# A change to a kernel

A Trainium2 kernel in raw Bass. Each change is traced through the code before it is run; then its result is given, and at the end why.

## The inputs

From the reference program:

~~~python
D_MODEL = 1024
BATCH = 1
SEQ = 1024
DEPTH = 1
DEC_BATCH = 8
DEC_SEQ = 1
PAST_LEN = 8192
PAGE_SIZE = 128
N_META = 16
MIX_WIDTH = D_MODEL
CONV_WIDTH = MIX_WIDTH // 2
CONV_K = 3
RWKV_WIDTH = MIX_WIDTH - CONV_WIDTH
RWKV_HEAD = 64
RWKV_HEADS = RWKV_WIDTH // RWKV_HEAD
W_LORA = 32
A_LORA = 32
G_LORA = 96
RW_COLS = 3 * RWKV_WIDTH + W_LORA + A_LORA + G_LORA
IN_COLS = 3 * CONV_WIDTH + RW_COLS
PEER_HEADS = 8
N_KEYS = 128
N_EXPERTS = N_KEYS * N_KEYS
PEER_TOPK = 16
QUERY_DIM = 256
HALF = QUERY_DIM // 2
PEER_BLOCK = 128
LN_EPS = 1e-5
GN_EPS = RWKV_HEAD * 1e-5
ALPHA = (2 * DEPTH) ** 0.25
BETA = (8 * DEPTH) ** -0.25
kernel_name = 'hymba_conv_rwkv7_peer_step'
_drawn_inputs = setup_inputs
def setup_inputs(seed: int = 0) -> dict:
    key = jax.random.key(seed)
    ks = jax.random.split(key, 32)
    f32 = jnp.float32
    nrm = lambda k, shape, s: jax.random.normal(k, shape, f32) * s
    L = DEPTH
    return {
        'x_prompt': nrm(ks[0], (BATCH, SEQ, D_MODEL), 1.0),
        'x_sample': nrm(ks[1], (DEC_BATCH, DEC_SEQ, D_MODEL), 1.0),
        'state_conv': nrm(ks[2], (L, DEC_BATCH, CONV_K - 1, CONV_WIDTH), 0.5),
        'state_shift': nrm(ks[3], (L, DEC_BATCH, D_MODEL), 1.0),
        'state_wkv': nrm(ks[4], (L, DEC_BATCH, RWKV_HEADS, RWKV_HEAD, RWKV_HEAD), 0.3),
        'meta_tokens': nrm(ks[5], (N_META, D_MODEL), 1.0),
        'ln_in_g': 1.0 + nrm(ks[6], (D_MODEL,), 0.02),
        'ln_in_b': nrm(ks[7], (D_MODEL,), 0.02),
        'w_in': nrm(ks[8], (L, D_MODEL, IN_COLS), D_MODEL ** -0.5),
        'conv_w': nrm(ks[9], (L, CONV_K, CONV_WIDTH), CONV_K ** -0.5),
        'mu': jax.random.uniform(ks[10], (L, RW_COLS), f32),
        'w0': jax.random.uniform(ks[11], (L, RWKV_WIDTH), f32, -3.0, 2.0),
        'w_up': nrm(ks[12], (L, W_LORA, RWKV_WIDTH), 0.5 * W_LORA ** -0.5),
        'a0': nrm(ks[13], (L, RWKV_WIDTH), 0.5),
        'a_up': nrm(ks[14], (L, A_LORA, RWKV_WIDTH), A_LORA ** -0.5),
        'g_up': nrm(ks[15], (L, G_LORA, RWKV_WIDTH), G_LORA ** -0.5),
        'k_k': 0.85 + nrm(ks[16], (L, RWKV_WIDTH), 0.05),
        'k_a': 1.0 + nrm(ks[17], (L, RWKV_WIDTH), 0.05),
        'r_k': nrm(ks[18], (L, RWKV_HEADS, RWKV_HEAD), 0.1),
        'gn_g': 1.0 + nrm(ks[19], (L, RWKV_WIDTH), 0.02),
        'gn_b': nrm(ks[20], (L, RWKV_WIDTH), 0.02),
        'w_o': nrm(ks[21], (L, MIX_WIDTH, D_MODEL), BETA * MIX_WIDTH ** -0.5),
        'ln1_g': 1.0 + nrm(ks[22], (L, D_MODEL), 0.02),
        'ln1_b': nrm(ks[23], (L, D_MODEL), 0.02),
        'w_q': nrm(ks[24], (L, D_MODEL, PEER_HEADS * QUERY_DIM), D_MODEL ** -0.5),
        'sub_keys': nrm(ks[25], (L, PEER_HEADS, 2, N_KEYS, HALF), HALF ** -0.5),
        'peer_u': nrm(ks[26], (L, N_EXPERTS, D_MODEL), D_MODEL ** -0.5),
        'peer_v': nrm(ks[27], (L, N_EXPERTS, D_MODEL), BETA),
        'ln2_g': 1.0 + nrm(ks[28], (L, D_MODEL), 0.02),
        'ln2_b': nrm(ks[29], (L, D_MODEL), 0.02),
    }
def setup_inputs(seed=0):
    import zlib
    import numpy as np
    out = dict(_drawn_inputs(seed))
    spreads = {}
    factors = {'k_k': 3.203, 'gn_g': 3.309, 'gn_b': 3.445, 'ln2_g': 2.708, 'ln2_b': 2.929}
    for name, (base, spread) in spreads.items():
        noise = np.random.default_rng([zlib.crc32(name.encode()), seed]).standard_normal(out[name].shape)
        drawn = base * np.exp(spread * noise) if base else spread * noise
        out[name] = __import__('jax').numpy.asarray(drawn.astype(out[name].dtype))
    for name, factor in factors.items():
        out[name] = (out[name] * factor).astype(out[name].dtype)
    return out
~~~

## The kernel

This version passes the check below. Parts that the changes do not touch are left out, as marked.

~~~python
from contextlib import ExitStack
import math
import concourse.bass as bass
from concourse import mybir
F32 = mybir.dt.float32
U32 = mybir.dt.uint32
ALU = mybir.AluOpType
ACT = mybir.ActivationFunctionType
AX_X = mybir.AxisListType.X
P = 128
D = 1024
KT = D // P
# ... lines 13 to 18 left out
HD = 64
# ... lines 20 to 28 left out
CHUNK = 64
# ... lines 30 to 38 left out
TOPK = 16
# ... lines 40 to 42 left out
RING = 8
# ... lines 44 to 53 left out
    def step(ins):
        count[0] += 1
        ins.then_inc(sem, 1)
        eng.wait_ge(sem, count[0])
    return step
def input_phase(nc, t, d):
    ctx = ExitStack()
    with ctx:
        NX = 3
        xrow = ctx.enter_context(nc.sbuf_tensor("xrow", [P, NX, D], F32))
# ... lines 64 to 67 left out
        conv_rows = ctx.enter_context(nc.sbuf_tensor("conv_rows", [2 * NS, CONVW], F32))
        key_rows = ctx.enter_context(nc.sbuf_tensor("key_rows", [N_KEYS, HP, P], F32))
        par_rows = ctx.enter_context(nc.sbuf_tensor("par_rows", [PAR_COLS, P], F32))
        turned = ctx.enter_context(nc.psum_tensor("turned", [P, 2, 512], F32))
        keys_ps = ctx.enter_context(nc.psum_tensor("keys_ps", [P, 2, 4, N_KEYS], F32))
        turned2 = ctx.enter_context(nc.psum_tensor("turned2", [P, 2, 512], F32))
        sem = lambda n: ctx.enter_context(nc.semaphore(n))
        const_loaded, conv_loaded = sem("const_loaded"), sem("conv_loaded")
        x_loaded = [sem(f"x_loaded{i}") for i in range(NX)]
        shift_loaded, ident_done, var_ready, std_ready = sem("shift_loaded"), sem("ident_done"), sem("var_ready"), sem("std_ready")
# ... lines 78 to 118 left out
        def _(pool):
            done = signals(pool)
            done(pool.memset(t.ident[:, :], 0.0), ident_done)
            done(pool.affine_select(out=t.ident[:, :], in_=t.ident[:, :], compare_op=ALU.not_equal, fill=1.0,
# ... lines 123 to 137 left out
        def _(dve):
# ... lines 139 to 141 left out
            def statistics(i):
# ... lines 143 to 148 left out
                dve.tensor_scalar(rstd[0:n, s, :], moments[0:n, s, 1:2], LN_EPS, None, ALU.add).then_inc(var_ready, 1)
            statistics(0)
            for i in range(TILES):
# ... lines 152 to 155 left out
                dve.wait_ge(std_ready, i + 1)
                step(dve.reciprocal(rstd[0:n, s, :], rstd[0:n, s, :]))
# ... lines 158 to 161 left out
        def _(pe):
            pe.wait_ge(ident_done, 5)
            for i in range(TILES):
# ... lines 165 to 168 left out
                for half in range(2):
                    if i >= 1:
                        pe.wait_ge(turned_read, 2 * i - 1 + half)
                    buf = (turned, turned2)[half]
                    for k in range(4):
                        kt = half * 4 + k
                        last = pe.transpose(buf[:, 0, k * P:k * P + n], xrow[0:n, s, kt * P:(kt + 1) * P], t.ident[0:n, 0:n])
                    last.then_inc(turned_ready, 1)
            pe.wait_ge(conv_loaded, 16 * (len(PARAMS) + 3))
            for c in range(4):
                last = pe.transpose(turned[:, 1, c * 16:c * 16 + 16], conv_rows[:, c * P:(c + 1) * P], t.ident[0:16, 0:16])
            pe.transpose(turned[:, 1, 64:64 + PAR_COLS], par_rows[:, :], t.ident[0:PAR_COLS, 0:PAR_COLS]).then_inc(turned_ready, 1)
            pe.wait_ge(keys_loaded, 16)
            for g in range(HP // 4):
                if g >= 2:
                    pe.wait_ge(keys_read, g - 1)
                for n in range(4):
                    last = pe.transpose(keys_ps[:, g % 2, n, :], key_rows[:, 4 * g + n, :], t.ident[:, :])
                last.then_inc(keys_turned, 1)
        @block.scalar
        def _(act):
            act_chain = ctx.enter_context(nc.semaphore("in_act_chain"))
            def root(i):
                s, n = i % NX, rows[i]
                act.wait_ge(var_ready, i + 1)
                act.activation(rstd[0:n, s, :], rstd[0:n, s, :], ACT.Sqrt).then_inc(std_ready, 1)
            root(0)
            for i in range(TILES):
# ... lines 197 to 200 left out
                for half in range(2):
                    buf = (turned, turned2)[half]
                    act.wait_ge(turned_ready, 2 * i + 1 + half)
                    act.activation(t.hT[:, half * 4:half * 4 + 4, c0:c0 + n],
                                   buf[:, 0, :].rearrange("p (k n) -> p k n", k=4)[:, :, 0:n], ACT.Copy).then_inc(turned_read, 1)
            act.wait_ge(turned_ready, 2 * TILES + 1)
            act.activation(t.par[:, :], turned[:, 1, 64:64 + PAR_COLS], ACT.Copy).then_inc(act_chain, 1)
            act.activation(t.conv_state[:, :, :], turned[:, 1, 0:64].rearrange("p (c n) -> p c n", c=4), ACT.Copy).then_inc(act_chain, 1)
            act.wait_ge(act_chain, 2)
            for g in range(HP // 4):
                act.wait_ge(keys_turned, g + 1)
                act.activation(t.keysT[:, 4 * g:4 * g + 4, :], keys_ps[:, g % 2, :, :], ACT.Copy).then_inc(keys_read, 1)
def project_phase(nc, t, d):
    ctx = ExitStack()
    with ctx:
        sb = lambda n, s: ctx.enter_context(nc.sbuf_tensor(n, s, F32))
        sem = lambda n: ctx.enter_context(nc.semaphore(n))
        NW = 3
# ... lines 219 to 232 left out
        jobs_ps = [ctx.enter_context(nc.psum_tensor(f"job_ps{i}", [P, 3, 512], F32)) for i in range(2)]
# ... lines 234 to 248 left out
        def param(n, c):
            return t.par[:, PARAMS.index(n) * PAIRS + c:PARAMS.index(n) * PAIRS + c + 1]
# ... lines 251 to 284 left out
        def _(pe):
            for i, (kind, c, c0, m) in enumerate(jobs):
                if i >= 2:
                    pe.wait_ge(job_read[i % 2], i // 2)
                if c0 is not None:
                    n = streamed.index(i)
                    pe.wait_ge(w_loaded[n % NW], 16 * (n // NW + 1))
                    for k in range(KT):
                        for a in range(3):
                            last = pe.matmul(jobs_ps[i % 2][0:m, a, 0:COLS3], w_ring[:, n % NW, k, 0:m],
                                             t.hT[:, k, a * COLS3:(a + 1) * COLS3], start=(k == 0), stop=(k == KT - 1))
                else:
# ... lines 297 to 299 left out
                    else:
# ... lines 301 to 304 left out
                        rows = slice(0, W_LORA) if kind == "w" else slice(W_LORA, 2 * W_LORA)
                        lhsT, rhs = lora_up[rows, c * P:(c + 1) * P], lora_wa[rows, :]
                    for a in range(3):
                        last = pe.matmul(jobs_ps[i % 2][:, a, 0:COLS3], lhsT, rhs[:, a * COLS3:(a + 1) * COLS3],
                                         start=True, stop=True)
                last.then_inc(job_done, 1)
        @block.scalar
        def _(act):
            done = signals(act)
            done(act.activation(t.samp[:, 5, 0:1, 0], t.ident[:, 0:1], ACT.Copy), act_chain)
            for i, (kind, c, _, m) in enumerate(jobs):
                if i in in_raw:
# ... lines 317 to 320 left out
                    done(act.activation(three(raw[0:m, n % 2, :]), ps(i, m), ACT.Sqrt if kind == "norm" else ACT.Copy), raw_ready)
# ... lines 322 to 328 left out
                elif kind == "w":
# ... lines 330 to 335 left out
                    act.activation(t.samp[:, 5, :, c], sig[:, 0:NS], ACT.Exp, scale=-LOG_DECAY).then_inc(act_chain, 1)
# ... lines 337 to 346 left out
                elif kind == "norm":
                    act.wait_ge(csig_ready, c + 1)
                    act.activation(p_inv[:, :], csig[:, :], ACT.Exp, scale=LOG_DECAY).then_inc(p_inv_ready, 1)
                    act.activation(sig[:, :], sig[:, :], ACT.Exp, scale=-LOG_DECAY).then_inc(p_prev_ready, 1)
                    act.wait_ge(p_inv_ready, c + 1)
                    act.activation(csig[:, :], csig[:, :], ACT.Exp, scale=-LOG_DECAY).then_inc(p_cum_ready, 1)
        @block.vector
        def _(dve):
# ... lines 355 to 368 left out
            for i, (kind, c, _, m) in enumerate(jobs):
# ... lines 370 to 397 left out
                elif kind == "norm":
                    dve.wait_ge(raw_ready, in_raw.index(i) + 1)
                    step(dve.tensor_scalar(p, p, 1e-12, None, ALU.max))
                    step(dve.reciprocal(p, p))
# ... lines 402 to 420 left out
class Stages:
    def __init__(self, sem, names):
        self.sem, self.names = sem, names
# ... lines 424 to 426 left out
    def done_by(self, ins, name):
        assert self.names[self.emitted % len(self.names)] == name, name
        self.emitted += 1
        ins.then_inc(self.sem, 1)
    def wait(self, eng, turn, *steps):
        steps = [(x, 0) if isinstance(x, str) else x for x in steps]
        eng.wait_ge(self.sem, turn * len(self.names) + max((1 - back) * len(self.names) + self.names.index(name) + 1
                                                         for name, back in steps))
PICK_STEPS = 16
def pick_step(dve, i, val, idx, k, best, neg_max, expert):
    sq = [P, TOPK, TOPK]
    flat, flat2 = k.sums[:].rearrange("p a b -> p (a b)"), k.sums2[:].rearrange("p a b -> p (a b)")
    if i == 0:
        return dve.tensor_tensor(k.sums[:], val[:, 0, :].unsqueeze(2).broadcast_to(sq), val[:, 1, :].unsqueeze(1).broadcast_to(sq), ALU.add)
# ... lines 441 to 450 left out
    if i == 6:
        return dve.tensor_single_scalar(k.half[:, 0, :], k.place[:, :], 4, ALU.logical_shift_right)
    if i == 7:
        return dve.tensor_single_scalar(k.half[:, 1, :], k.place[:, :], TOPK - 1, ALU.bitwise_and)
    if i in (8, 11):
        return dve.tensor_tensor(k.sums[:], k.half[:, i // 11, :].unsqueeze(2).broadcast_to(sq), k.iota[:, :].unsqueeze(1).broadcast_to(sq), ALU.is_equal)
    if i in (9, 12):
        return dve.tensor_tensor(k.sums[:], k.sums[:], idx[:, i // 12, :].unsqueeze(1).broadcast_to(sq), ALU.mult)
    if i in (10, 13):
        return dve.tensor_reduce(k.number[:, i // 13, :], k.sums[:], AX_X, ALU.add)
# ... lines 461 to 464 left out
def pick_experts(dve, step, rows, val, idx, k, best, expert):
    n = slice(0, rows)
    sq = [rows, TOPK, TOPK]
    step(dve.tensor_tensor(k.sums[n], val[n, 0, :].unsqueeze(2).broadcast_to(sq), val[n, 1, :].unsqueeze(1).broadcast_to(sq), ALU.add))
    flat, flat2 = k.sums[n].rearrange("p a b -> p (a b)"), k.sums2[n].rearrange("p a b -> p (a b)")
# ... lines 470 to 474 left out
    step(dve.tensor_single_scalar(k.half[n, 0, :], k.place[n, :], 4, ALU.logical_shift_right))
    step(dve.tensor_single_scalar(k.half[n, 1, :], k.place[n, :], TOPK - 1, ALU.bitwise_and))
    for j in range(2):
        step(dve.tensor_tensor(k.sums[n], k.half[n, j, :].unsqueeze(2).broadcast_to(sq), k.iota[n, :].unsqueeze(1).broadcast_to(sq), ALU.is_equal))
        step(dve.tensor_tensor(k.sums[n], k.sums[n], idx[n, j, :].unsqueeze(1).broadcast_to(sq), ALU.mult))
        step(dve.tensor_reduce(k.number[n, j, :], k.sums[n], AX_X, ALU.add))
    return dve.scalar_tensor_tensor(out=expert[n, :], in0=k.number[n, 0, :], scalar=float(N_KEYS), in1=k.number[n, 1, :],
                                    op0=ALU.mult, op1=ALU.add)
def pick_tiles(nc, ctx, name):
    k = Tiles()
    k.sums = ctx.enter_context(nc.sbuf_tensor(name + "_sums", [P, TOPK, TOPK], F32))
    k.sums2 = ctx.enter_context(nc.sbuf_tensor(name + "_sums2", [P, TOPK, TOPK], F32))
    k.place = ctx.enter_context(nc.sbuf_tensor(name + "_place", [P, TOPK], U32))
    k.half = ctx.enter_context(nc.sbuf_tensor(name + "_half", [P, 2, TOPK], U32))
# ... lines 489 to 493 left out
class Stages:
    def __init__(self, sem, names):
        self.sem, self.names = sem, names
        self.emitted = 0
    def start(self, eng):
        eng.sem_inc(self.sem, len(self.names))
    def at(self, name):
        assert self.names[self.emitted % len(self.names)] == name, name
        self.emitted += 1
        return self.sem
    def value(self, turn, *steps):
        steps = [(x, 0) if isinstance(x, str) else x for x in steps]
        return turn * len(self.names) + max((1 - back) * len(self.names) + self.names.index(name) + 1 for name, back in steps)
def steady_phase(nc, t, d):
    ctx = ExitStack()
    with ctx:
        sb = lambda n, s, dt=F32: ctx.enter_context(nc.sbuf_tensor(n, s, dt))
        sem = lambda n: ctx.enter_context(nc.semaphore(n))
        H = PEER_HEADS
# ... lines 513 to 518 stand in the diff
        diag = sb("diag", [P, RING, P])
        idx = sb("idx", [P, 4, TOPK], U32)
        best, neg_max = sb("head_best", [P, 2, TOPK]), sb("neg_max", [P, 2, 1])
        ex, total = sb("head_ex", [P, 2, TOPK]), sb("head_total", [P, 2, 1])
        hu, act_v = sb("hu", [P, 2, TOPK]), sb("act_v", [P, 2, TOPK])
        res, y = sb("res", [P, D]), sb("y_rows", [P, D])
        ln2_gb, ln1_gb = sb("ln2_gb", [P, 2, D]), sb("ln1_gb", [P, 2, D])
        stats, moments, rstd = sb("ep_stats", [P, 12]), sb("ep_moments", [P, 2]), sb("ep_rstd", [P, 1])
        ops = sb("ops", [P, 5, PAIRS, P])
        al2, be2, ka2, rh2, vt2 = (ops[:, j] for j in range(5))
        o = sb("wkv_o", [P, PAIRS, P])
        yc, lora = sb("yc_block", [P, PAIRS, P]), sb("lora_block", [G_LORA, P])
        tile = lambda n: sb(n, [P, PAIRS, CHUNK])
        ud, ue, nd, r_, q_ = (tile(n) for n in ("ud", "ue", "nd", "r_", "q_"))
        shared = sb("front_shared", [P, 6, PAIRS, CHUNK])
        g_ka, g_br, g_kr, be_t, ka_t, v_t = (shared[:, i] for i in range(6))
        rk, square, gn_std = (shared[:, 2 * i:2 * i + 2].rearrange("p a c n -> p (a c n)").rearrange("p (c n) -> p c n", c=PAIRS) for i in range(3))
        u2, n2, u4, n4, u8, n8 = (tile(n) for n in ("u2", "n2", "u4", "n4", "u8", "n8"))
        mt, m_, m2, xx, sa = u2, n2, u4, n4, u8
# ... lines 538 to 558 left out
        samp_rows, samp_vecs, samp_sa = diag[0:R, 0:2, :], per_head(diag[0:BH, 2:5, :]), diag[0:BH, 5, 0:HD]
# ... lines 560 to 562 left out
        assert EACH == RING
        samp_top = flat(ops[:, 0]).rearrange("p (j h a k) -> p j h a k", j=2, h=H, a=2)
        samp_val, samp_place = samp_top[:, 0], samp_top[:, 1]
        samp_best, samp_ex, samp_total = (ops[0:NS, 1, i, :].rearrange("p (h k) -> p h k", h=H) for i in range(3))
        samp_total = samp_total[:, :, 0:1]
        samp_expert = sb("samp_expert", [NS, H, TOPK], U32)
        samp_idx, samp_gate, samp_hu = sb("samp_idx", [P, EACH], U32), sb("samp_gate", [P, EACH]), sb("samp_hu", [P, EACH])
        by_token = sb("by_token", [P, NS])
        y_samp, x_samp = w_o[0:NS, 0, :], w_o[:, 1, :]
        SAMPLE_HEADS = {(5, 2): 0, (5, 7): 1, (5, 12): 2, (6, 2): 3, (6, 7): 4, (6, 12): 5, (7, 1): 6, (7, 3): 7}
        out_ps = ctx.enter_context(nc.psum_tensor("ep_ps", [P, 2, 512], F32))
        front_ps = ctx.enter_context(nc.psum_tensor("front_ps", [P, 4, 512], F32))
        bank = [front_ps[:, i, :] for i in range(4)]
        wide_ps = front_ps[:, 0:2, :]
        x_ps = ctx.enter_context(nc.psum_tensor("x_ps", [P, 2, 512], F32))
        x = flat(x_ps[:, :, :])
        u_landed = [sem(f"u_landed{s}") for s in range(RING)]
        v_landed = [sem(f"v_landed{s}") for s in range(RING)]
        wq_loaded = [sem(f"wq_loaded{s}") for s in range(NW)]
        consts, const_loaded, ops_loaded, h_loaded = sem("st_consts"), sem("st_const_loaded"), sem("ops_loaded"), sem("h_loaded")
# ... lines 583 to 590 stand in the diff
        state_loaded, vecs_loaded, rows_stored, samp_stored = (
            sem("samp_state_loaded"), sem("samp_vecs_loaded"), sem("samp_rows_stored"), sem("samp_stored"))
        samp_turned, samp_copied, samp_chain = sem("samp_turned"), sem("samp_copied"), sem("samp_chain")
        SAMP_STEPS = 20
        conv_w_loaded = [sem(f"conv_w_loaded{i}") for i in range(N_CONV_W)]
        conv_done, conv_read, cg_ready, conv_chain, conv_y_ready = (
            sem("conv_done"), sem("conv_read"), sem("cg_ready"), sem("conv_chain"), sem("conv_y_ready"))
        conv_stored = [sem("conv_stored0"), sem("conv_stored1")]
        samp_diff, samp_exp, samp_picked, samp_idx_stored, samp_idx_loaded, x_samp_loaded = (
            sem("samp_diff"), sem("samp_exp"), sem("samp_picked"), sem("samp_idx_stored"), sem("samp_idx_loaded"), sem("x_samp_loaded"))
        samp_gelu, samp_var, samp_std, y_samp_ready, y_samp_stored, samp_end = (
            sem("samp_gelu"), sem("samp_var"), sem("samp_std"), sem("y_samp_ready"), sem("y_samp_stored"), sem("samp_end"))
        HALVES = [["U", "N", "BT", "U2", "N2", "KA", "R1", "U4", "Q1", "N4", "KT", "R2", "U8", "Q2", "N8"],
                  ["VT", "R3", "Q3", "BR", "MT", "M", "KR", "M2", "Z1", "X", "Z", "SA", "S", "O"]]
        PRODUCTS = HALVES[0] + HALVES[1]
        products = Stages(sem("wkv_products"), PRODUCTS)
        copies = Stages(sem("wkv_copies"), ["be_t", "u2", "n2", "u4", "n4", "ka_t", "u8", "n8", "v_t", "mt", "m", "m2", "xx", "sa", "o"])
        vectors = Stages(sem("wkv_vectors"), ["ud", "r", "nd", "q", "ue", "g_ka", "r1", "q1", "r2", "q2", "r3", "q3", "g_br", "g_kr",
# ... lines 609 to 615 left out
        front_pe = Stages(sem("front_pe"), ["mean", "bonus", "gate", "var", "mix", "turned"]
# ... lines 617 to 632 left out
        assert FRONT_END <= (H - 1) * TOPK + TOPK - 4
        assert SCORE_SLOTS[1] + TOP_LAG < 6 * TOPK and SCORE_SLOTS[3] + TOP_LAG < 7 * TOPK
# ... lines 635 to 649 left out
        def over_turns(eng, a_turn, finish):
# ... lines 651 to 656 left out
            a_turn(0, 0, None, sums=False)
# ... lines 658 to 662 left out
            a_turn(TBLOCKS * H, 0, None, dots_left=False)
# ... lines 664 to 668 left out
        def before_turns(chunk_step, conv_slot, slot):
# ... lines 670 to 678 left out
            assert n > CONV_SLOTS
# ... lines 680 to 700 left out
        def _(sp):
# ... lines 702 to 704 left out
            def load_half(half):
                cols = slice(half * CHUNK, (half + 1) * CHUNK)
                for j in range(5):
                    sp.dma_start(ops[:, j, :, cols], d["op_blocks"][0, :, j, :, cols]).then_inc(ops_loaded, 16)
# ... lines 709 to 775 left out
            sp.sem_inc(y_free, 1)
# ... lines 777 to 781 left out
            def store_y(b):
                sp.wait_ge(y_ready, b + 1)
                sp.sem_inc(waited_sp, 1)
                sp.dma_start(d["y_prompt"][0, bass.ds(b * P, P), :], y[:, :]).then_inc(y_stored, 16)
                sp.wait_ge(y_stored, b * 16 + 16)
                sp.sem_inc(waited_sp, 1)
                sp.sem_inc(y_free, 1)
# ... lines 789 to 831 left out
        def _(pool):
# ... lines 833 to 859 left out
            assert n_consts[0] == N_CONSTS, n_consts
# ... lines 861 to 886 left out
            for s in range(RING):
                gather(pool, u[:, s, :], d["peer_u"][0], idx[:, 0, s:s + 1]).then_inc(u_landed[s], 16)
            def a_turn(turn, n, nb, sums=True, dots_left=True, new_block=None, old_block=None):
                last = n == H - 1 and ending(turn)
                for s in range(TOPK):
                    own = s + RING < TOPK
                    row = (s + RING) % TOPK
                    if dots_left:
                        if row == 0 and not last:
# ... lines 896 to 898 left out
                        pool.wait_ge(dots, turn * TOPK + s + 1)
                        pool.sem_inc(waited_pool, 1)
                        index = samp_idx[:, row:row + 1] if last and not own else idx[:, (n if own else n + 1) % 4, row:row + 1]
                        gather(pool, u[:, s % RING, :], d["peer_u"][0], index).then_inc(u_landed[s % RING], 16)
                    if sums or not own:
                        pool.wait_ge(v_used, turn * TOPK + s - RING + 1)
                        pool.sem_inc(waited_pool, 1)
                        index = idx[:, (n - 1 if own else n) % 4, row:row + 1] if own or dots_left else samp_idx[:, row:row + 1]
                        gather(pool, v[:, s % RING, :], d["peer_v"][0], index).then_inc(v_landed[s % RING], 16)
            over_turns(pool, a_turn, lambda b: None)
        @block.tensor
        def _(pe):
            def chunk_step(ci, name, dst):
                al, be, ka, rh, vt = (x[:, :, dst:dst + CHUNK] for x in (al2, be2, ka2, rh2, vt2))
                def product(name, pairs, V=(), A=()):
# ... lines 914 to 923 left out
                    for c in range(PAIRS):
                        for head in range(2):
                            rows = slice(head * HD, (head + 1) * HD)
                            for n, (a, b) in enumerate(pairs):
                                last = pe.matmul(ps(name)[rows, c, :], a[rows, c, :], b[rows, :] if b is eye else b[rows, c, :],
                                                 start=(n == 0), stop=(n == len(pairs) - 1))
                    last.then_inc(products.at(name), 1)
# ... lines 931 to 943 left out
            def norm_slot(nb, s, rows):
# ... lines 945 to 954 left out
                elif s == 2:
# ... lines 956 to 959 left out
                    for c in range(PAIRS):
                        last = pe.matmul(bank[2][:, c * P:(c + 1) * P], g_up[:, c * P:(c + 1) * P], lora[:, :], start=True, stop=True)
                    last.then_inc(front_pe.at("gate"), 1)
# ... lines 963 to 966 left out
                elif s in MIX_AT:
# ... lines 968 to 975 left out
                    for half in range(2):
                        last = pe.matmul(wide_ps[0:rows, half, :], y_in[:, 0:rows], w_o[:, kt, half * 512:(half + 1) * 512],
                                         start=(kt == 0), stop=(kt == KT - 1))
                    if kt == KT - 1:
                        last.then_inc(front_pe.at("mix"), 1)
            def turn_h1(nb, rows):
                pe.wait_ge(front_dve.sem, front_dve.value(nb, "h1"))
                pe.sem_inc(waited_pe, 1)
                for kt in range(KT):
                    last = pe.transpose(bank[kt // 4][:, (kt % 4) * P:(kt % 4) * P + rows], h[0:rows, kt * P:(kt + 1) * P],
                                        t.ident[0:rows, 0:rows])
                last.then_inc(front_pe.at("turned"), 1)
            def query(nb, j, rows):
# ... lines 989 to 991 left out
                for kt in range(KT):
                    last = pe.matmul(bank[2 + j % 2][:, 0:rows], w_q[:, j % NW, kt, :], h1T[:, kt, 0:rows],
                                     start=(kt == 0), stop=(kt == KT - 1))
                last.then_inc(front_pe.at(f"q{j}"), 1)
# ... lines 996 to 1025 left out
            def sample_state(nb):
                pe.wait_ge(front_dve.sem, front_dve.value(nb, (f"top{HP - 1}", 1)))
                for c in range(PAIRS):
                    for head in range(2):
                        r = slice(head * HD, (head + 1) * HD)
                        last = pe.matmul(bank[0][r, c * HD:(c + 1) * HD], st[r, c, :], eye[r, :], start=True, stop=True)
                last.then_inc(state_turned, 1)
                pe.wait_ge(samp_chain, SAMP_STEPS)
                pe.matmul(bank[1][:, 0:BH], samp_o[:, :, :].rearrange("p a b -> p (a b)"), t.ident[0:BH, 0:BH],
                          start=True, stop=True).then_inc(samp_turned, 1)
            def a_turn(turn, n, nb, sums=True, dots_left=True, new_block=None, old_block=None):
                head = (n - 1) % H
                for s in range(TOPK):
                    if sums:
                        if n == 1 and s == 0:
                            pe.wait_ge(sum_read, 1 if old_block is None else old_block + 2)
                        pe.wait_ge(v_landed[s % RING], (turn * 2 + s // RING - 1) * 16)
                        pe.wait_ge(diag_ready, (turn - 1) * TOPK + s + 1)
                        for half in range(2):
                            mm = pe.matmul(out_ps[:, half, :], diag[:, s % RING, :], v[:, s % RING, half * 512:(half + 1) * 512],
# ... lines 1046 to 1053 left out
                if not dots_left:
                    pe.wait_ge(front_dve.sem, front_dve.value(TBLOCKS, f"top{HP - 1}"))
                    for e in range(EACH):
                        pe.wait_ge(v_landed[e], (turn * 2 + 1) * 16)
                        pe.wait_ge(diag_ready, turn * TOPK + e + 1)
                        for half in range(2):
                            mm = pe.matmul(wide_ps[0:NS, half, :], diag[:, e, 0:NS], v[:, e, half * 512:(half + 1) * 512],
# ... lines 1061 to 1065 left out
            for half in range(2):
                pe.transpose(bank[half][0:R, 0:P], samp[:, half * R:(half + 1) * R], t.ident[:, :]).then_inc(samp_turned, 1)
            pe.sem_inc(v_used, RING)
            pe.sem_inc(sum_read, 1)
# ... lines 1070 to 1094 left out
            for c in range(PAIRS):
                last = pe.transpose(bank[2][0:NS + 2, c * P:(c + 1) * P], t.z_out[:, c, :], t.ident[:, :])
            last.then_inc(samp_turned, 1)
# ... lines 1098 to 1101 left out
        def _(act):
            def chunk_step(ci, name, dst):
                copied = {"BT": be_t, "U2": u2, "N2": n2, "U4": u4, "N4": n4, "KT": ka_t, "U8": u8, "N8": n8, "VT": v_t, "MT": mt,
                          "M": m_, "M2": m2, "X": xx, "SA": sa, "O": o[:, :, dst:dst + CHUNK]}
                if name in copied:
                    act.wait_ge(products.sem, products.value(ci, name))
                    act.activation(copied[name][:, :, :], ps(name), ACT.Copy).then_inc(copies.at(reader[name][1]), 1)
            def sample_state():
                act.wait_ge(state_turned, 1)
                act.activation(flat(s_out), bank[0][:, 0:PAIRS * HD], ACT.Copy).then_inc(state_out, 1)
                act.wait_ge(samp_turned, 4)
                for hd in range(2):
                    r = slice(hd * HD, (hd + 1) * HD)
                    src = bank[1][r, 0:BH].rearrange("p (b c h) -> p h c b", b=NS, c=PAIRS)[:, hd]
                    act.activation(o[r, :, 0:NS], src, ACT.Copy).then_inc(samp_copied, 1)
# ... lines 1117 to 1119 left out
            def front_slot(nb, f):
                rows = rows_of(nb)
                if f < NORM:
                    chunk_step(*chunk_slot(nb, f))
                elif f == NORM + 2:
                    act.wait_ge(front_dve.sem, front_dve.value(nb, "centred"))
                    act.activation(flat(square), flat(o), ACT.Square).then_inc(front_act.at("square"), 1)
                elif f == NORM + 5:
                    act.wait_ge(front_dve.sem, front_dve.value(nb, "var"))
                    act.activation(flat(gn_std), flat(gn_std), ACT.Sqrt).then_inc(front_act.at("gn_std"), 1)
                elif f == NORM + 17:
                    act.wait_ge(front_dve.sem, front_dve.value(nb, "ln_var"))
                    act.activation(rs1[0:rows, :], rs1[0:rows, :], ACT.Sqrt).then_inc(front_act.at("ln_std"), 1)
                elif f == H1T_AT:
                    act.wait_ge(front_pe.sem, front_pe.value(nb, "turned"))
                    for half in range(2):
                        ins = act.activation(h1T[:, 4 * half:4 * half + 4, 0:rows],
                                             bank[half].rearrange("p (k n) -> p k n", k=4)[:, :, 0:rows], ACT.Copy)
                    ins.then_inc(front_act.at("h1T"), 1)
# ... lines 1139 to 1144 stand in the diff
            def a_turn(turn, n, nb, sums=True, dots_left=True, new_block=None, old_block=None):
                par = n % 2
# ... lines 1147 to 1161 stand in the diff
                    if s == 4 and dots_left and not last:
                        exp_of(turn + 1, 1 - par)
                    if rows_of(nb) == NS and (n, s) == (0, 0):
                        sample_state()
                    if rows_of(nb) == NS and (n, s) == (7, 4):
                        sample_exp()
                    for f in front_steps(turn, n, nb, s):
                        front_slot(nb, f)
                    if isinstance(turn, int) and turn == 0:
                        front_rest(front_slot, s)
# ... lines 1172 to 1181 stand in the diff
            def finish(b):
                act.wait_ge(var_ready, b + 1)
                act.activation(rstd[:, :], rstd[:, :], ACT.Sqrt).then_inc(std_ready, 1)
            copies.start(act)
            front_act.start(act)
            for half in range(2):
                act.wait_ge(samp_turned, half + 1)
                act.activation(samp_rows[:, half, :], bank[half][0:R, 0:P], ACT.Copy).then_inc(samp_copied, 1)
            def conv_slot(n):
                unit = finished_unit(n)
                if unit is not None:
                    c, third, kind = unit_of(unit)
                    i = unit // 3
                    if kind == "cg":
                        if i >= 2:
                            act.wait_ge(conv_read, 2 * i - 3)
                        act.wait_ge(conv_done, unit + 1)
                        act.activation(conv_cg[:, i % 2, :], out_ps[:, unit % 2, 0:COLS3], ACT.Copy).then_inc(cg_ready, 1)
                before = finished_unit(n - 1) if n else None
                if before is not None and before % 3 == 2:
                    c, third, _ = unit_of(before)
                    i = before // 3
                    act.wait_ge(conv_y_ready, i + 1)
                    act.dma_start(d["y_conv"][:, c, third * COLS3:(third + 1) * COLS3], conv_y[:, i % 2, :]).then_inc(conv_stored[i % 2], 16)
            before_turns(chunk_step, conv_slot, front_slot)
            act.wait_ge(samp_turned, 3)
            act.activation(z_rows, bank[2][0:NS + 2, :], ACT.Copy).then_inc(samp_copied, 1)
            front_to_head_0(front_slot)
            front_to_head_1(front_slot)
            exp_of(0, 0)
            over_turns(act, a_turn, finish)
            act.wait_ge(samp_var, 1)
            act.activation(rs1[0:NS, :], rs1[0:NS, :], ACT.Sqrt).then_inc(samp_std, 1)
# ... lines 1215 to 1221 stand in the diff
                return mask[:, :].unsqueeze(1).broadcast_to([P, PAIRS, CHUNK])
            def chunk_step(ci, name, dst):
                def masked(step, out, mask):
                    dve.wait_ge(products.sem, products.value(ci, name))
                    dve.tensor_tensor(out[:, :, :], ps(name), wide(mask), ALU.mult).then_inc(vectors.at(step), 1)
                def plus_eye(step, out, x, x_step):
                    dve.wait_ge(vectors.sem, vectors.value(ci, x_step))
                    dve.tensor_tensor(out[:, :, :], x[:, :, :], wide(eye), ALU.add).then_inc(vectors.at(step), 1)
                def plus(step, out, own):
                    dve.wait_ge(products.sem, products.value(ci, name))
                    dve.wait_ge(vectors.sem, vectors.value(ci, own))
                    dve.tensor_tensor(out[:, :, :], ps(name), out[:, :, :], ALU.add).then_inc(vectors.at(step), 1)
                sums = {"R1": (r_, "r"), "Q1": (q_, "q"), "R2": (r_, "r1"), "Q2": (q_, "q1"), "R3": (r_, "r2"), "Q3": (q_, "q2"),
                        "Z1": (r_, "r3"), "Z": (r_, "z1")}
                if name == "U":
                    dve.wait_ge(vectors.sem, vectors.value(ci, ("s", 1)))
                    masked("ud", ud, upper_in)
                    plus_eye("r", r_, ud, "ud")
# ... lines 1240 to 1247 left out
                elif name in sums:
                    plus(reader[name][1], *sums[name])
                elif name == "S":
                    dve.wait_ge(products.sem, products.value(ci, "S"))
                    dve.tensor_tensor(st_new[:, :, :], ps("S"), st[:, :, :], ALU.add).then_inc(vectors.at("s_sum"), 1)
# ... lines 1253 to 1257 left out
            def front_step(nb, name, ins):
                ins.then_inc(front_dve.at(name), 1)
                dve.wait_ge(front_dve.sem, front_dve.value(nb, name))
                dve.sem_inc(waited_dve, 1)
            def norm_slot(nb, s, rows):
                def per_pair(n):
                    i = PARAMS.index(n) * PAIRS
                    return t.par[:, i:i + PAIRS].unsqueeze(2).broadcast_to([P, PAIRS, P])
                of, vf, sf = flat(o), flat(vt2), flat(gn_std)
                hr, n = h[0:rows, :], slice(0, rows)
# ... lines 1268 to 1281 left out
                elif s == 6:
                    dve.wait_ge(front_act.sem, front_act.value(nb, "gn_std"))
                    front_step(nb, "inv", dve.reciprocal(sf, sf))
# ... lines 1285 to 1288 left out
                elif s == 8:
                    front_step(nb, "plus", dve.tensor_tensor(of, of, vf, ALU.add))
                    dve.wait_ge(front_pe.sem, front_pe.value(nb, "gate"))
# ... lines 1292 to 1301 left out
                elif s == 18:
                    dve.wait_ge(front_act.sem, front_act.value(nb, "ln_std"))
                    front_step(nb, "ln_inv", dve.reciprocal(rs1[n, :], rs1[n, :]))
# ... lines 1305 to 1308 left out
            def top16(nb, j, rows):
# ... lines 1310 to 1313 left out
                dve.sem_inc(waited_dve, 1)
# ... lines 1315 to 1331 left out
            def sample_pick(n, s):
# ... lines 1333 to 1338 left out
                elif (n, s) == (7, 5):
                    dve.wait_ge(samp_exp, 1)
                    step(dve.tensor_reduce(samp_total, samp_ex, AX_X, ALU.add))
                    step(dve.reciprocal(samp_total, samp_total))
                    done(dve.tensor_tensor(samp_ex, samp_ex, samp_total.broadcast_to([NS, H, TOPK]), ALU.mult), samp_picked)
            def pick(turn, par, head, step):
                step(pick_experts(dve, step, P, t.top_val[:, head], t.top_idx[:, head], k, best[:, par, :], idx[:, head % 4, :]))
                step(dve.tensor_scalar(neg_max[:, par, :], best[:, par, 0:1], -1.0, None, ALU.mult))
                dve.sem_inc(picked, 1)
            def pick_slot(turn, par, head, s):
                for i in range(s * PICK_STEPS // TOPK, (s + 1) * PICK_STEPS // TOPK):
                    if i == 0:
                        dve.wait_ge(exp_ready, turn + 1)
                    else:
                        dve.wait_ge(turn_chain, turn * TURN_STEPS + i)
                    dve.sem_inc(waited_dve, 1)
                    if i == PICK_STEPS - 1:
                        dve.wait_ge(v_used, turn * TOPK - TOPK + RING)
                        dve.sem_inc(waited_dve, 1)
                    pick_step(dve, i, t.top_val[:, head], t.top_idx[:, head], k, best[:, par, :], neg_max[:, par, :],
                              idx[:, head % 4, :]).then_inc(turn_chain, 1)
            def counted(sem, base):
                n = [0]
                def step(ins):
                    n[0] += 1
                    ins.then_inc(sem, 1)
                    dve.wait_ge(sem, base + n[0])
                    dve.sem_inc(waited_dve, 1)
                return step, n
            def a_turn(turn, n, nb, sums=True, dots_left=True, new_block=None, old_block=None):
                par = n % 2
                if new_block is not None:
                    step, _ = counted(block_chain, (new_block - 1) * BLOCK_STEPS)
                    step(dve.tensor_scalar(res[:, :], x, ALPHA, None, ALU.mult))
                    take_rows(new_block)
                if not dots_left:
                    dve.wait_ge(x_samp_loaded, 16 * NS)
                    for e in range(EACH):
                        dve.wait_ge(u_landed[e], (turn * 2 + 1) * 16)
                        dve.tensor_tensor_reduce(u[:, e, :], u[:, e, :], x_samp, 1.0, 0.0, ALU.mult, ALU.add,
                                                 samp_hu[:, e:e + 1]).then_inc(dots, 1)
                    dve.wait_ge(samp_gelu, 1)
                    dve.wait_ge(samp_idx_loaded, 32)
                    dve.tensor_tensor(samp_hu[:, :], samp_hu[:, :], samp_gate[:, :], ALU.mult).then_inc(act_ready, 1)
                    return
                picks = not (ending(turn) and n >= H - 2)
                spread = sums and picks and not (ending(turn) and n == H - 3)
                if old_block is not None:
                    finish(old_block, 0)
                for s in range(TOPK):
                    dve.wait_ge(u_landed[s % RING], (turn * 2 + s // RING + 1) * 16)
                    dve.tensor_tensor_reduce(u[:, s % RING, :], u[:, s % RING, :], x, 1.0, 0.0, ALU.mult, ALU.add,
                                             hu[:, par, s:s + 1]).then_inc(dots, 1)
                    if rows_of(nb) == NS and (n, s) == (0, 0):
                        sample_state()
                    if rows_of(nb) == NS:
                        sample_pick(n, s)
                    for f in front_steps(turn, n, nb, s):
                        front_slot(nb, f)
                    if isinstance(turn, int) and turn == 0:
# ... lines 1399 to 1426 stand in the diff
                dve.wait_ge(x_taken, b + 1)
            FINISH_AT = {0: 0, 1: 1, 2: 2, 4: 3, 5: 4, 6: 5}
            FINISH_CHAIN = (0, 0, 2, 3, 5, 6)
            def finish(b, part):
                if part is None:
                    return
                step, _ = counted(block_chain, b * BLOCK_STEPS + 1 + FINISH_CHAIN[part])
                if part == 0:
                    dve.wait_ge(v_used, (b + 1) * (H * TOPK) + RING)
                    dve.wait_ge(y_free, b + 1)
                    dve.tensor_tensor(y[:, :], flat(out_ps[:, :, :]), res[:, :], ALU.add).then_inc(sum_read, 1)
                elif part == 1:
                    dve.wait_ge(sum_read, b + 2)
                    step(dve.bn_stats(stats[:, 0:6], y[:, 0:512]))
                    step(dve.bn_stats(stats[:, 6:12], y[:, 512:1024]))
                elif part == 2:
                    step(dve.bn_aggr(moments[:, :], stats[:, :]))
                    dve.tensor_scalar(rstd[:, :], moments[:, 1:2], LN_EPS, None, ALU.add).then_inc(var_ready, 1)
                elif part == 3:
                    dve.wait_ge(std_ready, b + 1)
                    step(dve.reciprocal(rstd[:, :], rstd[:, :]))
# ... lines 1448 to 1450 left out
                else:
                    dve.tensor_tensor(y[:, :], y[:, :], ln2_gb[:, 1, :], ALU.add).then_inc(y_ready, 1)
# ... lines 1453 to 1463 left out
            def param(n, c):
                return t.par[:, PARAMS.index(n) * PAIRS + c:PARAMS.index(n) * PAIRS + c + 1]
            def conv_slot(n):
# ... lines 1467 to 1473 left out
                cols = slice(third * COLS3, (third + 1) * COLS3)
# ... lines 1475 to 1477 left out
                if kind == "hv" and not taps:
                    dve.wait_ge(cg_ready, i + 1)
                    dve.wait_ge(conv_done, unit + 1)
                    conv_step(dve.tensor_tensor(conv_z[:, cols], product_ps, conv_cg[:, i % 2, :], ALU.mult))
# ... lines 1482 to 1489 left out
                    conv_step(dve.tensor_scalar(y_out, conv_z[:, cols], param("cw2", c), None, ALU.mult))
# ... lines 1491 to 1510 left out
            dve.wait_ge(v_used, TBLOCKS * H * TOPK + EACH + RING)
# ... lines 1512 to 1518 left out
            last_step(dve.reciprocal(rs1[0:NS, :], rs1[0:NS, :]))
# ... lines 1520 to 1535 left out
def build(nc, d):
    t = Tiles()
    outer = ExitStack()
    with outer:
        sb = lambda n, s: outer.enter_context(nc.sbuf_tensor(n, s, F32))
        t.h_stored, t.spilled = (
            [outer.enter_context(nc.semaphore(f"{n}{i}")) for i in range(c)]
# ... lines 1543 to 1546 left out
        t.ident, t.head_ones = sb("ident", [P, P]), sb("head_ones", [P, P])
        t.par = sb("par", [P, PAR_COLS])
        t.mu_lora = t.par[:, PAR_COLS - 2:]
# ... lines 1550 to 1553 left out
        t.rings = sb("rings", [P, 2 * RING, D])
# ... lines 1555 to 1592 left out
~~~

## The check

Each version is built for the chip and then run in the instruction-level simulator with its race detector on. The run must end, and the outputs must be finite and agree with the reference within bounds. A version can fail by a data race, a semaphore race, a deadlock, NaN or inf, wrong values, a read of memory that it has not written, or a refusal by the build. The simulator fills memory that was never written with NaN and refuses most reads of bytes that still belong to an earlier tile.

## Change 1, to the kernel above

~~~diff
--- before.py
+++ after.py
@@ -513,6 +513,8 @@
         flat = lambda x: x.rearrange("p a b -> p (a b)")
         N_CONSTS = 28
         DIAG_LEAD = 2
+        HALF = TOPK // 2
+        GELU_AT, GATE_AT = HALF, HALF + 2
         NW = 4
         k = pick_tiles(nc, ctx, "ep")
         u, v = t.rings[:, 0:RING, :], t.rings[:, RING:2 * RING, :]
@@ -583,8 +585,8 @@
         x_taken, turn_chain, block_chain, start_chain = sem("x_taken"), sem("turn_chain"), sem("block_chain"), sem("start_chain")
         picked, dots, gelu_ready, act_ready, diag_ready, v_used = (
             sem("picked"), sem("dots"), sem("gelu_ready"), sem("act_ready"), sem("diag_ready"), sem("v_used"))
-        exp_ready, sum_read, var_ready, std_ready, y_ready, y_stored, y_free = (
-            sem("exp_ready"), sem("sum_read"), sem("ep_var"), sem("ep_std"), sem("ep_y"), sem("ep_y_stored"), sem("y_free"))
+        exp_ready, total_ready, sum_read, var_ready, std_ready, y_ready, y_stored, y_free = (
+            sem("exp_ready"), sem("total_ready"), sem("sum_read"), sem("ep_var"), sem("ep_std"), sem("ep_y"), sem("ep_y_stored"), sem("y_free"))
         waited_pool, waited_dve, waited_pe, waited_sp = (sem(f"waited_{e}") for e in ("pool", "dve", "pe", "sp"))
         state_turned, state_out, state_stored, h1_stored = sem("state_turned"), sem("state_out"), sem("state_stored"), sem("h1_stored")
         sample_ready = sem("sample_ready")
@@ -1139,6 +1141,10 @@
                 for j in queries(f):
                     act.wait_ge(front_pe.sem, front_pe.value(nb, f"q{j}"))
                     act.activation(q[:, j % 2, 0:rows], bank[2 + j % 2][:, 0:rows], ACT.Copy).then_inc(front_act.at(f"q{j}"), 1)
+            def gelu(turn, par, half):
+                cols = slice(half * HALF, (half + 1) * HALF)
+                act.wait_ge(dots, turn * TOPK + (half + 1) * HALF)
+                act.activation(act_v[:, par, cols], hu[:, par, cols], ACT.Gelu).then_inc(gelu_ready, 1)
             def exp_of(turn, par):
                 act.wait_ge(picked, turn + 1)
                 act.activation(ex[:, par, :], best[:, par, :], ACT.Exp, bias=neg_max[:, par, :], accum_out=total[:, par, :]).then_inc(exp_ready, 1)
@@ -1147,15 +1153,18 @@
                 last = n == H - 1 and ending(turn)
                 def diagonal(s):
                     act.wait_ge(v_used, (turn - 1) * TOPK + s + 1)
-                    act.activation(diag[:, s % RING, :], t.ident[:, :], ACT.Copy, scale=act_v[:, 1 - par, s:s + 1]).then_inc(diag_ready, 1)
+                    gate = act_v[:, 1 - par, s:s + 1] if s < TOPK else act_v[:, par, s - TOPK:s - TOPK + 1]
+                    act.activation(diag[:, s % RING, :], t.ident[:, :], ACT.Copy, scale=gate).then_inc(diag_ready, 1)
                 for s in range(TOPK):
-                    if sums:
-                        if s == 0:
-                            act.wait_ge(act_ready, turn)
-                            for early in range(DIAG_LEAD):
-                                diagonal(early)
-                        if s + DIAG_LEAD < TOPK:
-                            diagonal(s + DIAG_LEAD)
+                    i = s + DIAG_LEAD
+                    if i == HALF and sums:
+                        act.wait_ge(act_ready, turn * 2)
+                    if i == TOPK and dots_left:
+                        act.wait_ge(act_ready, turn * 2 + 1)
+                    if i < TOPK and sums or i >= TOPK and dots_left:
+                        diagonal(i)
+                    if s == GELU_AT and dots_left:
+                        gelu(turn, par, 0)
                     if s == 12 and not dots_left:
                         act.wait_ge(dots, turn * TOPK + EACH)
                         act.activation(samp_hu[:, :], samp_hu[:, :], ACT.Gelu).then_inc(samp_gelu, 1)
@@ -1172,10 +1181,9 @@
                     if old_block is not None and s == 3:
                         finish(old_block)
                 if dots_left:
-                    act.wait_ge(dots, (turn + 1) * TOPK)
-                    act.activation(act_v[:, par, :], hu[:, par, :], ACT.Gelu).then_inc(gelu_ready, 1)
+                    gelu(turn, par, 1)
                 else:
-                    act.wait_ge(act_ready, turn + 1)
+                    act.wait_ge(act_ready, turn * 2 + 1)
                     for e in range(EACH):
                         act.wait_ge(v_used, turn * TOPK + e + 1)
                         act.activation(diag[:, e, 0:NS], by_token[:, :], ACT.Copy, scale=samp_hu[:, e:e + 1]).then_inc(diag_ready, 1)
@@ -1215,7 +1223,7 @@
         @block.vector
         def _(dve):
             done = signals(dve)
-            TURN_STEPS = 17
+            TURN_STEPS = 16
             BLOCK_STEPS = 8
             step = lambda ins: done(ins, start_chain)
             def wide(mask):
@@ -1399,28 +1407,38 @@
                         front_rest(front_slot, s)
                     if old_block is not None and s:
                         finish(old_block, FINISH_AT.get(s))
+                    if s == GATE_AT:
+                        gates(turn, par, 0)
                     if spread:
                         pick_slot(turn, par, (n + 2) % H, s)
-                step, steps = counted(turn_chain, turn * TURN_STEPS + (PICK_STEPS if spread else 0))
                 if spread:
                     dve.wait_ge(turn_chain, turn * TURN_STEPS + PICK_STEPS)
                     dve.sem_inc(waited_dve, 1)
                     dve.sem_inc(picked, 1)
-                dve.wait_ge(exp_ready, turn + 1)
-                step(dve.reciprocal(total[:, par, :], total[:, par, :]))
-                dve.wait_ge(gelu_ready, turn + 1)
-                dve.scalar_tensor_tensor(out=act_v[:, par, :], in0=act_v[:, par, :], scalar=total[:, par, :], in1=ex[:, par, :],
-                                         op0=ALU.mult, op1=ALU.mult).then_inc(act_ready, 1)
+                gates(turn, par, 1)
                 if spread:
-                    assert steps[0] == 1, steps
-                elif picks:
+                    return
+                if picks:
                     if sums:
                         dve.wait_ge(v_used, turn * TOPK - TOPK + RING)
                         dve.sem_inc(waited_dve, 1)
+                    step, steps = counted(turn_chain, turn * TURN_STEPS)
                     pick(turn + 2, par, (n + 2) % H, step)
                     assert steps[0] == TURN_STEPS, steps
                 else:
-                    dve.sem_inc(turn_chain, TURN_STEPS - steps[0])
+                    dve.sem_inc(turn_chain, TURN_STEPS)
+            def gates(turn, par, half):
+                cols = slice(half * HALF, (half + 1) * HALF)
+                if half == 0:
+                    dve.wait_ge(exp_ready, turn + 1)
+                    dve.sem_inc(waited_dve, 1)
+                    dve.reciprocal(total[:, par, :], total[:, par, :]).then_inc(total_ready, 1)
+                    dve.wait_ge(total_ready, turn + 1)
+                    dve.sem_inc(waited_dve, 1)
+                dve.wait_ge(gelu_ready, turn * 2 + half + 1)
+                dve.sem_inc(waited_dve, 1)
+                dve.scalar_tensor_tensor(out=act_v[:, par, cols], in0=act_v[:, par, cols], scalar=total[:, par, :], in1=ex[:, par, cols],
+                                         op0=ALU.mult, op1=ALU.mult).then_inc(act_ready, 1)
             def take_rows(b):
                 dve.wait_ge(front_pe.sem, front_pe.value(b, "turned"))
                 dve.tensor_copy(x, h[:, :]).then_inc(x_taken, 1)
~~~

### Trace

**Step 1: the hunks in order.**
- Constants: `HALF` = 8, `GELU_AT` = 8, `GATE_AT` = 10.
- Semaphores: `total_ready` is new.
- Scalar engine: new `gelu(turn, par, half)` on `hu` and `act_v` columns 0:8 or 8:16, incrementing `gelu_ready`.
- Scalar `diagonal(s)` now takes s up to 17, with the `act_v` parity chosen by s. The loop issues `diagonal(s + 2)`. The `act_ready` wait moves from s = 0 to s = 6 and s = 14.
- Scalar turn end: `gelu(turn, par, 1)`. The sample wait becomes `turn * 2 + 1`.
- Vector engine: `TURN_STEPS` goes from 17 to 16.
- Vector `a_turn`: `gates(..., 0)` runs at s = 10 and `gates(..., 1)` at the turn's end. `gates` touches `total`, `ex`, `act_v` and increments `total_ready` and `act_ready`.

**Step 2: diagonal counts.** PE waits `diag_ready >= (turn - 1) * TOPK + s + 1`.
- Turn 0 (`sums=False`): only i = 16 and 17 pass, so `diag_ready` = 2, written to slots 0 and 1 from `act_v[:, 0, 0:2]`.
- Turn 1: i = 2..15 bring it to 16, and i = 16, 17 to 18.
- Turn t ends at 16t + 2. The closing turn has `dots_left=False`, so it adds 14 and reaches 16T.
The sample part then adds `EACH` more, as PE's `turn * TOPK + e + 1` expects. Slots, order and counts agree.

**Step 3: ring reuse of `diag`.** `diagonal(16)` in turn t waits `v_used >= 16t + 1`. The initial 8 leaves 16t - 7 matmul steps, which is turn t's s = 8, the previous user of slot 0. Slot 1 follows in the same way. Closed by `act.wait_ge(v_used, (turn - 1) * TOPK + s + 1)`.

**Step 4: `act_ready` values.** The two increments of turn t give 2t + 1 and 2t + 2. At s = 14 the wait is 2t + 1, which covers columns 0:8 for i = 16, 17 and for the next turn's i = 2..7. At s = 6 of turn t + 1 the wait is 2(t + 1) = 2t + 2, which covers columns 8:16. In the sample part the previous total is 2T and the vector engine adds one, so 2T + 1 matches. The diagonals' reads of `act_v` are therefore ordered.

**Step 5: `gelu` and `gates`.** `gelu(t, par, 0)` waits `dots >= 16t + 8`, met by the dot of s = 7. `gates(t, par, 0)` sits after the dot of s = 10 and waits `gelu_ready >= 2t + 1`. Half 1 waits 2t + 2. The reciprocal is followed by `dve.wait_ge(total_ready, turn + 1)`, so its same-engine read is guarded. `exp_ready >= t + 1` comes from `exp_of` in turn t - 1, or `exp_of(0, 0)` for turn 0. The operands are SBUF fp32 slices, with `total` a [P, 1] scalar, which is legal.

**Step 6: is there a cycle?** The vector engine at s = 10 needs the scalar engine's s = 8. That needs `diagonal(10)` with `v_used >= 16(t - 1) + 11`, which is PE step s = 2, whose diagonal was issued long before. The scalar engine at s = 14 needs the vector engine's s = 10. Nothing printed loops back.

**Step 7: `turn_chain`.** A spread turn makes 16 `pick_step` increments. The unspread `pick` made 17 with the reciprocal, so 16 without it, which matches the assertion. The last branch adds 16. Bases of `turn * 16` stay aligned.

**Step 8: which waits left with the removed block?** The old code ran `act.wait_ge(act_ready, turn)` at s = 0, ahead of everything in the turn. Besides the diagonals, `exp_of(turn + 1, 1 - par)` at s = 4 stood behind it. That instruction writes `ex[:, 1 - par, :]` and, through `accum_out`, `total[:, 1 - par, :]`. Does anything else order it after the previous turn's gates?

Take turn 2, head parity 0. At s = 4 it issues `exp_of(3, 1)`, writing `ex[:, 1]` and `total[:, 1]`. Turn 1's `gates(1, 1, 1)` reads `total[:, 1, :]` and `ex[:, 1, 8:16]`. The new code waits `act_ready >= 4` only at s = 6, when i == `HALF`. Before s = 4 the scalar engine has seen only `act_ready >= 3`, from turn 1's s = 14, which covers half 0.

**Step 9: does `picked` close it?** `exp_of(3, 1)` waits `picked >= 4`. Turn 1 is spread, and its ending is `dve.sem_inc(picked, 1)` followed by `gates(turn, par, 1)`. The increment is made before the gate instruction is issued, so `picked` says nothing about its reads. In turn 0 the order differs: `pick` follows the gates, so `exp_of(2, 0)` is safer. Turn 1 is the first exposed one.

**Step 10: do the other waits close it?**
- `gelu(1, 1, 1)` precedes the gate, which waits on it, so it gives the opposite direction.
- Turn 2's diagonals i = 2..6 wait at most `v_used >` 22, that is `>= 16 + 7 = 23`. Removing 8 leaves 15 matmul steps, turn 1's s = 14. Its value row was gathered by pool at turn 1's s = 6 behind `dots >= 23`. All of that precedes the end of turn 1 on the vector engine.
- `finish(old_block)` at s = 3 waits `var_ready`, which comes later on the vector queue, but only in turns with an old block.
- `front_slot` at s = 0..3 may wait on `front_dve`, or on a product that depends on a vector step. The slot mapping is left out. The printed scalar slots have such waits at `NORM + 2`, `+5` and `+17`, while the query copies wait on `front_pe`. These are incidental and cannot be shown to guard every head.

The Trainium skill's architecture page says engines run in parallel and synchronize only through semaphores, so the scalar write and the vector read are unordered where no such slot intervenes.

**Step 11: effect.** The vector engine is reading `ex` and the inverted `total` for head t while the scalar engine may overwrite both with head t + 2's values. Timing may often favour the gate, but no printed edge requires it.

**Step 12: remaining places.** `hu[:, par]` is rewritten two turns later, after `gates` waited `gelu_ready`. `act_v[:, par, 0:8]` is rewritten by `gelu` at turn t, s = 8, after the scalar engine's own diagonals read it: by then that engine has waited `v_used` from matmuls that waited `diag_ready` for those diagonals. Both parity reuses hold.

**Step 13: weighing.** Counts, ring slots and progress all check. The one fault found is the write of `ex` and `total` by `exp_of` at s = 4, now ahead of the s = 6 `act_ready` wait, against `gates(..., 1)` of the previous turn. The likely result is a data race report in an early spread turn. The remaining doubt is the unseen front slots that might order it.

Verdict before the run: it fails with a data race (chance of passing: 12 in 100).

### Result

The version failed with a data race.

~~~text
RaceCondition: Single-core race (core 0)
WRITE(head_ex) without proper synchronization with prior op READ(head_ex) which is DVE instruction #647, but this WRITE is only synchronized with DVE instructions through #646.
Prior Instruction I-29830 : DVE TensorScalarPtr out=[dt.float32@act_v_set+24:[[32, 128], [1, 8]]] in=[dt.float32@act_v_set+24:[[32, 128], [1, 8]], dt.float32@head_total_set+1:[[2, 128], [1, 1]], dt.float32@head_ex_set+24:[[32, 128], [1, 8]]] op0=AluOpType.mult reverse0=False op1=AluOpType.mult reverse1=False apply_transpose=False is_tensor_scalar_addr=False is_scalar_tensor_tensor=True is_tensor_tensor_scan=False negate_second_output=False  update:S[act_ready]++1
Current Instruction I-25506 : ACT Activation wait:S[picked]>=4 out=[dt.float32@head_ex_set+16:[[32, 128], [1, 16]], dt.float32@head_total_set+1:[[2, 128], [1, 1]]] in=[dt.float32@head_best_set+16:[[32, 128], [1, 16]], dt.float32@neg_max_set+1:[[2, 128], [1, 1]], 1, 0] func=ActivationFunctionType.Exp  update:S[exp_ready]++1
~~~

## Trying a fix

Steps 8 and 9 found this: DVE #647 is `gates(1, 1, 1)`, reading `head_ex` from offset 24; the ACT write waiting `picked>=4` is `exp_of(3, 1)`. The repair can put `act_ready >= turn * 2` ahead of it; one moved wait still covers `diagonal(8)`.

~~~diff
--- before.py
+++ after.py
@@ -1158,5 +1158,5 @@
                 for s in range(TOPK):
                     i = s + DIAG_LEAD
-                    if i == HALF and sums:
+                    if s == 4 and sums:
                         act.wait_ge(act_ready, turn * 2)
                     if i == TOPK and dots_left:
~~~

At s = 4 the scalar engine now waits for both gates of the previous turn before `exp_of` overwrites `ex` and `total`; turn 0 has no earlier reader. The awaited gates need only the scalar engine's previous turn, whose `gelu` calls are already issued, and the kernel before the change waited at s = 0, so a new cycle is unlikely. Counts stay unchanged. The remaining risk is a hidden later fault, perhaps in a left-out front slot or the reused `diag` storage. Chance of passing: 88 in 100.

The patched version passed the check.

The run passed in the simulator, so the moved wait orders this pair without a reported cycle; it was not run on a chip. The patch cures the fault. It also orders a little more than this pair needs: `diagonal(6)` and `diagonal(7)`, which read first-half columns, now stand behind the second gate too. In the forecast, "need only the scalar engine's previous turn" is false: `gates(1, 1, 1)` also needs `exp_of(1, 1)` from turn 0 and vector-engine work.

## Why change 1 failed

In the spread turns of the first kernel `picked` also preceded the gate multiply, but `act.wait_ge(act_ready, turn)` at `s == 0` stood ahead of `exp_of`. The deciding rule comes from the message and, in the Trainium skill's architecture page, from the statement that engines synchronize only through semaphores and unsynced access is a real hazard. A chip could read the newer head's values there (not run).

The trace in hindsight. The verdict before the run was right, and by the real cause; steps 8 and 9 decided it. Recounted: `act_ready` 3 against 4, `v_used >= 23`, 15 matmul steps and `dots >= 23` all hold. Step 10 rested on left-out lines for the front slots; the failing run settles that they do not order this pair. The patched version puts the wait for 2t at `s == 4`, and its pass agrees with that reading.

To carry over. When a semaphore wait is moved later or split in halves on one engine, list each instruction that stood behind the old wait, and, for the accesses of other engines, check that each one that overwrites what another engine reads or writes, or reads what another engine writes, is still behind a wait that passes only after that access.
